# A change to a kernel

A Trainium2 kernel in raw Bass. Each change is traced through the code before it is run; then its result is given, and at the end why.

## The inputs

From the reference program:

~~~python
D_MODEL = 1024
BATCH = 1
SEQ = 256
DEPTH = 1
CHUNK = 64
Q_BLOCK = 128
DA_HEADS = 8
DA_HEAD_DIM = 64
SB_HEADS = 16
SB_HEAD_DIM = 64
DA_QK = DA_HEADS * DA_HEAD_DIM
DA_V = DA_HEADS * 2 * DA_HEAD_DIM
SB_W = SB_HEADS * SB_HEAD_DIM
IN_SIZES = (DA_QK, DA_QK, DA_QK, DA_QK, DA_V, SB_W, SB_W, SB_W, D_MODEL, D_MODEL)
IN_COLS = sum(IN_SIZES)
N_EXPERTS = 32
TOP_K = 4
D_EXPERT = D_MODEL
SWIGLU_LIMIT = 7.0
SWIGLU_ALPHA = 1.702
EXPERT_BLOCK = 256
EPS = 1e-6
kernel_name = "hybrid_diffattn_stickbreak_moe_adaln"
_drawn_inputs = setup_inputs
def setup_inputs(seed: int = 0) -> dict:
    key = jax.random.key(seed)
    ks = jax.random.split(key, 24)
    f32 = jnp.float32
    D, E, F = D_MODEL, N_EXPERTS, D_EXPERT
    nrm = lambda k, shape, s: jax.random.normal(k, shape, f32) * s
    return {
        "x": nrm(ks[0], (BATCH, SEQ, D), 1.0),
        "c": nrm(ks[1], (BATCH, D), 1.0),
        "w_ada": nrm(ks[2], (DEPTH, D, 6 * D), 0.5 * D ** -0.5),
        "b_ada": nrm(ks[3], (DEPTH, 6 * D), 0.02),
        "norm1_g": 1.0 + nrm(ks[4], (DEPTH, D), 0.02),
        "w_in": nrm(ks[5], (DEPTH, D, IN_COLS), D ** -0.5),
        "lam_q1": nrm(ks[6], (DEPTH, DA_HEAD_DIM), 0.1),
        "lam_k1": nrm(ks[7], (DEPTH, DA_HEAD_DIM), 0.1),
        "lam_q2": nrm(ks[8], (DEPTH, DA_HEAD_DIM), 0.1),
        "lam_k2": nrm(ks[9], (DEPTH, DA_HEAD_DIM), 0.1),
        "subln_g": 1.0 + nrm(ks[10], (DEPTH, 2 * DA_HEAD_DIM), 0.02),
        "w_pa": nrm(ks[11], (DEPTH, DA_V, D), DA_V ** -0.5),
        "w_pb": nrm(ks[12], (DEPTH, SB_W, D), SB_W ** -0.5),
        "w_o": nrm(ks[13], (DEPTH, D, D), D ** -0.5),
        "norm2_g": 1.0 + nrm(ks[14], (DEPTH, D), 0.02),
        "router_w": nrm(ks[15], (DEPTH, D, E), D ** -0.5),
        "router_b": nrm(ks[16], (DEPTH, E), 0.01),
        "w_gu": nrm(ks[17], (DEPTH, E, D, 2 * F), D ** -0.5),
        "b_gu": nrm(ks[18], (DEPTH, E, 2 * F), 0.02),
        "w_down": nrm(ks[19], (DEPTH, E, F, D), F ** -0.5),
        "b_down": nrm(ks[20], (DEPTH, E, D), 0.02),
        "final_g": 1.0 + nrm(ks[21], (D,), 0.02),
    }
def setup_inputs(seed=0):
    import zlib
    import numpy as np
    out = dict(_drawn_inputs(seed))
    spreads = {}
    factors = {'norm1_g': 3.512,
     'lam_q1': 4.032,
     'lam_k2': 8.0,
     'subln_g': 10.862,
     'b_gu': 8.0,
     'b_down': 34.804,
     'final_g': 20.578,
     'norm2_g': 3.26,
     'router_b': 4.493}
    for name, (base, spread) in spreads.items():
        noise = np.random.default_rng([zlib.crc32(name.encode()), seed]).standard_normal(out[name].shape)
        drawn = base * np.exp(spread * noise) if base else spread * noise
        out[name] = __import__('jax').numpy.asarray(drawn.astype(out[name].dtype))
    for name, factor in factors.items():
        out[name] = (out[name] * factor).astype(out[name].dtype)
    return out
~~~

## The kernel

This version passes the check below. Parts that the changes do not touch are left out, as marked.

~~~python
import math
from contextlib import ExitStack
import concourse.bass as bass
import numpy as np
from concourse import mybir
F32 = mybir.dt.float32
I32 = mybir.dt.int32
ALU = mybir.AluOpType
ACT = mybir.ActivationFunctionType
AX = mybir.AxisListType
P = 128
D = 1024
T = 256
KT = D // P
TT = T // P
DH = 64
DAH, SBH = 8, 16
CHUNKMASK = 64
NE, TOPK = 32, 4
EPS = 1e-6
LAM_INIT = 0.8 - 0.6 * math.exp(-0.3 * 0)
FAR = 1e30
LIMIT, ALPHA = 7.0, 1.702
CW = 512
ADA = 12
# ... lines 26 to 32 stand in the diff
VALUES = (4, 5, 10, 11)
CAP = 64
FCAP = 32
FURTHER_BLOCKS = (T - CAP) // FCAP
PAIRS = NE // 2
# ... lines 38 to 42 left out
        self.engine, self.sem, self.base, self.steps = engine, sem, 0, 0
    def then(self, instruction):
        instruction.then_inc(self.sem, 1)
        self.steps += 1
        self.engine.wait_ge(self.sem, self.base + self.steps)
    def start_at(self, base):
        self.base, self.steps = base, 0
def build(nc, x, c, w_ada, b_ada, norm1_g, w_in, lam_q1, lam_k1, lam_q2, lam_k2, subln_g, w_pa, w_pb, w_o,
          norm2_g, router_w, router_b, w_gu, b_gu, w_down, b_down, final_g, out):
    ctx = ExitStack()
    with ctx:
        def sb(name, shape, dt=F32):
            return ctx.enter_context(nc.sbuf_tensor(name, shape, dt))
        def sem(name):
            return ctx.enter_context(nc.semaphore(name))
        gu_ring = sb("gu_ring", [P, 16, 2048])
        down_ring = sb("down_ring", [P, 4, 2048])
        qkT = down_ring[:, :, :].rearrange("p s n -> p (s n)").rearrange("p (i b t) -> p i b t", i=2, b=16)
        v_sb = gu_ring[:, 8:10, :].rearrange("p i (t n) -> p i t n", t=TT)
        hT = gu_ring[:, 10, :].rearrange("p (k t) -> p k t", k=KT)
        g1b = gu_ring[:, 10, 0:D]
        g1diag = gu_ring[:, 10, D:2 * D].rearrange("p (k n) -> p k n", k=KT)
        gateT = gu_ring[:, 12:14, :].rearrange("p i (k t) -> p i k t", k=KT)
        oaT = gu_ring[:, 14, :].rearrange("p (k t) -> p k t", k=KT)
        obT = gu_ring[:, 15, :].rearrange("p (k t) -> p k t", k=KT)
        da_w = gu_ring[:, 15, 0:768].rearrange("p (b n) -> p b n", b=2)
        da_wT = gu_ring[:, 15, 768:1536].rearrange("p (b n) -> p b n", b=2)
        mergedT = gu_ring[:, 11, :].rearrange("p (k t) -> p k t", k=KT)
# ... lines 71 to 76 stand in the diff
            at[0] += n
            assert at[0] <= 5120
            return scratch[:, at[0] - n:at[0]]
        da_s = part(4 * 384).rearrange("p (b m n) -> p b m n", b=2, m=2)
        sb_q = part(2 * 384).rearrange("p (b n) -> p b n", b=2)
        rows = (scratch[:, at[0]:at[0] + CW], scratch[:, at[0] - 768:at[0] - 768 + CW], scratch[:, 0:CW])
        ada_sum = scratch[:, at[0]:at[0] + ADA_COLS]
        second_sum = scratch[:, at[0] + 2 * CW:at[0] + 4 * CW]
# ... lines 85 to 107 left out
        before = sb("before", [P, P])
# ... lines 109 to 116 left out
        bgu = sb("bgu", [P, NE, 16])
# ... lines 118 to 143 left out
        bank = [ctx.enter_context(nc.psum_tensor(f"bank{n}", [P, 512], F32)) for n in range(8)]
# ... lines 145 to 155 left out
        filled = sem("filled")
# ... lines 157 to 169 left out
        vec_ready = sem("vec_ready")
        lam_done = sem("lam_done")
        lam_exp = sem("lam_exp")
        sq_done = sem("sq_done")
        ms_ready = sem("ms_ready")
        root_ready = sem("root_ready")
        xn_ready = sem("xn_ready")
# ... lines 177 to 182 stand in the diff
        exp_ready = sem("exp_ready")
        w_ready = sem("w_ready")
        wT_done = sem("wT_done")
        wT_ready = sem("wT_ready")
# ... lines 187 to 221 left out
        bgu_done = sem("bgu_done")
# ... lines 223 to 266 left out
        def group_chunk(group, h):
            return gu_ring[:, group_slots(group)[h], :].rearrange("p (k n) -> p k n", n=CW)
        def wait_group(eng, group, h):
            chunk = 2 * group + h
            eng.wait_ge(slot_in[group_slots(group)[h]], (chunk // 8 + 1) * 16)
# ... lines 272 to 295 left out
        EMPTIED_HT = KT
        block = ctx.enter_context(nc.Block())
        @block.sync
        def _(sp):
            def load_gu(expert, half, j):
                first = 8 * half + 2 * j
                sp.dma_start(gu_ring[:, first:first + 2, :].rearrange("p r n -> p (r n)"),
                             w_gu[0, bass.ds(expert, 1), j * 2 * P:(j + 1) * 2 * P, :]
                             .rearrange("a (p r) n -> p (a r n)", r=2)).then_inc(slot_in[first], 16)
# ... lines 305 to 314 left out
            for a in range(2):
                for kt in range(KT):
                    if (a, kt) == (0, 2):
                        for rows_, src in ((slice(R_C, R_N1), c[0, :].rearrange("(r f) -> r f", f=P)),
# ... lines 319 to 322 left out
                            sp.dma_start(xn[rows_, 0, 0:P], src).then_inc(small_in, 16)
                    sp.dma_start(ada_chunk(kt, a), w_ada[0, kt * P:(kt + 1) * P, 0:ADA_COLS]
                                 .rearrange("p (q n) -> p q n", q=2)[:, :, a * CW:(a + 1) * CW]).then_inc((ada_in, ada_late)[a][kt], 16)
                for n in range(2):
                    load_group_chunk(n, a)
            for n, (w, g) in enumerate(GROUPS):
                if n < 2:
                    continue
                if n == len(GROUPS) - 1:
                    sp.wait_ge(sbpv_done, SBH)
                    for half in range(2):
                        sp.dma_start(y_sb[64 * half:64 * half + NE, :], b_down[0, :, half * 512:(half + 1) * 512]
# ... lines 335 to 337 left out
                    load_gu(1, 1, 0)
                if n >= 4:
                    former = GROUPS[n - 4]
                    if former[0] == "ada":
# ... lines 342 to 347 stand in the diff
                                 router_w[0, :, :].rearrange("(j p r) e -> p j (r e)", p=P, r=2)).then_inc(router_in, 16)
                    sp.dma_start(rb_sb[:], router_b[0:1, :]).then_inc(router_in, 16)
                for h in range(2):
                    slot = group_slots(n)[h]
                    if w == "ada":
                        kt, cols = 2 * (g % 4) + h, slice(g // 4 * ADA_COLS, (g // 4 + 1) * ADA_COLS)
                        sp.dma_start(gu_ring[:, slot, :], w_ada[0, kt * P:(kt + 1) * P, cols]).then_inc(slot_in[slot], 16)
                    else:
                        load_group_chunk(n, h)
            for j in range(4):
                if j == 2:
                    sp.wait_ge(merged_ready, 4)
                    for pair in (2, 3):
                        load_gu(1, 1, pair)
                if j < 3:
                    sp.wait_ge(filled, 2 * (len(FILL) - 3 + j))
                else:
                    sp.wait_ge(mixed_done, 4)
                load_gu(0, 0, j)
            sp.wait_ge(x1_ready, 4)
            sp.wait_ge(g2b_done, 1)
# ... lines 369 to 372 left out
            def load_gu_pair(item, half, j):
                if j == 0:
                    passes_made = sp.value_load(passes[0:1, 2, bass.ds(item - 1, 1)], min_val=1, max_val=T * TOPK // FCAP + 1)
                sp.wait_ge(gu_used, item * 8 + (2 * j - 14))
                if j == 0:
                    sp.wait_ge(f_gu_done, passes_made)
                load_gu(item, half, j)
            def load_down_half(item, a):
                sp.wait_ge(down_used, item * 2 + (a - 1))
# ... lines 382 to 385 left out
            sp.wait_ge(passes_ready, 1)
# ... lines 387 to 408 left out
            sp.wait_ge(down_used, 2 * NE - 1)
            sp.dma_start(fgb, final_g.partition_broadcast(P)).then_inc(fg_in, 16)
            for tt in range(TT):
                sp.wait_ge(out_ready, tt + 1)
                sp.dma_start(out[0, tt * P:(tt + 1) * P, :], xres[:, tt, :]).then_inc(out_done, 16)
            sp.wait_ge(out_done, 16 * TT)
# ... lines 415 to 444 left out
        def _(act):
            own = Order(act, act_own)
            A = nc.scalar.activation
            for row, a, b in ((R_LQ, lam_q1, lam_q2), (R_LK, lam_k1, lam_k2)):
                act.dma_start(xn[row:row + 1, 0, 0:DH], a[0:1, :]).then_inc(small_in, 16)
                act.dma_start(xn[row:row + 1, 0, DH:P], b[0:1, :]).then_inc(small_in, 16)
# ... lines 451 to 456 left out
            for tt in range(TT):
                A(hT[:, 4 * tt:4 * tt + 4, :], xres[:, tt, :].rearrange("p (k t) -> p k t", k=4), ACT.Square,
                  accum_out=stat[:, tt:tt + 1]).then_inc(sq_done, 1)
            act.wait_ge(ms_ready, 1)
            A(stat[:, 4:6], stat[:, 2:4], ACT.Sqrt).then_inc(root_ready, 1)
            act.wait_ge(lam_done, 1)
            for n in range(2):
                A(lam[:, n:n + 1], bank[(7, 4)[n]][:, 256:257], ACT.Exp).then_inc(lam_exp, 1)
            def copy_rows(part_):
                act.wait_ge(ada_summed, part_)
                A(rows[part_], bank[5][:, :], ACT.Copy).then_inc(rows_ready, 1)
            act.wait_ge(ada_first, 1)
            A(rows[0][:, 0:T], bank[5][:, 0:T], ACT.Copy).then_inc(rows_ready, 1)
            act.wait_ge(xT_done, 4)
            for kt in range(KT):
                if kt % 4 == 0:
# ... lines 473 to 479 stand in the diff
                if g >= 12:
# ... lines 481 to 488 stand in the diff
                A(dst, src, function, scale=scale).then_inc(emptied, 1)
            def differential(s):
                if s < DAH:
                    m = s % 2
                    for i in range(2):
                        for t in range(TT):
                            act.wait_ge(max_ready, 4 * s + 2 * i + t + 1)
                            span = slice(0, 128) if t == 0 else slice(128, 384)
                            A(da_s[:, i, m, span], da_s[:, i, m, span], ACT.Exp,
                              bias=smax[:, i, 2 * m + t:2 * m + t + 1],
                              accum_out=ssum[:, i, 2 * m + t:2 * m + t + 1]).then_inc(exp_ready, 1)
                if s >= 3:
# ... lines 501 to 504 left out
                    A(da_wT[:, h % 2, :], bank[6][:, 0:384], ACT.Copy).then_inc(wT_ready, 1)
# ... lines 506 to 515 left out
            A(osq[:], osq[:], ACT.Sqrt).then_inc(root_ready, 1)
            nc.scalar.preload_act_table(ACT.Sigmoid)
            def keep_and_stop(h):
# ... lines 519 to 522 left out
                A(sb_q[:, h % 2, :], z, ACT.Sigmoid, scale=-1.0).then_inc(beta_ready, 1)
                if h >= 3:
                    act.wait_ge(sbaT_done, h - 2)
                A(sb_s[:, h % 3, :], z, ACT.Sigmoid).then_inc(sigma_ready, 1)
            def turned(h):
# ... lines 528 to 530 left out
                A(sb_a[:, h % 3, :], bank[2 + h % 4][:, 0:384], ACT.Copy).then_inc(sbaT_ready, 1)
            for s in range(24):
                if s % 2 == 1 and s < 16:
                    empty(12 + s // 4, (s // 2) % 2, turn_gate(s // 2))
                elif s % 2 == 1:
                    half, h = (s - 16) // 4, (s // 2) % 2
                    act.wait_ge(filled, 2 * FILL["pa", half] + h + 1)
                    b = 4 * half + 2 * h
                    A(mergedT[:, b:b + 2, :].rearrange("p k t -> p (k t)"), bank[turn_pa(s // 2 - 8) % 2][:, :], ACT.Copy
                      ).then_inc(emptied, 1)
                if s in (7, 9, 11, 13):
                    n = (s - 7) // 2
                    act.wait_ge(oaT_done, n + 1)
                    A(oaT[:, 2 * n:2 * n + 2, :].rearrange("p k t -> p (k t)"), bank[turn_oaT(n) % 2][:, :], ACT.Copy,
                      scale=nsub[:, 0:1]).then_inc(emptied, 1)
                if s == 19:
                    for n in range(2):
                        act.wait_ge(g1b_done, n + 1)
                        A(g1b[:, n * 512:(n + 1) * 512], bank[turn_g1b(n) % 2][:, :], ACT.Copy).then_inc(emptied, 1)
# ... lines 550 to 556 left out
            A(g2b, bank[TURN_G2B % 2][:, :], ACT.Copy).then_inc(emptied, 1)
            for tt in range(TT):
# ... lines 559 to 562 left out
                A(xn[:, tt, :], xres[:, tt, :], ACT.Square, accum_out=stat[:, tt:tt + 1]).then_inc(sq_done, 1)
                act.wait_ge(ms_ready, 3 + tt)
                A(stat[:, 4 + tt:5 + tt], stat[:, 2 + tt:3 + tt], ACT.Sqrt).then_inc(root_ready, 1)
            for tt in range(TT):
                act.wait_ge(top_ready, tt + 1)
                A(r_b[:, tt, :], lg[:, tt, :], ACT.Exp, bias=small[:, tt:tt + 1]).then_inc(gexp_ready, 1)
            def copy_back(item):
                act.wait_ge(back_done, item + 2)
                A(back[:], bank[5][:, 0:T], ACT.Copy).then_inc(back_ready, 1)
# ... lines 572 to 580 left out
            def expert(item):
                count = further_count(act, item)
                act.wait_ge(g_done, item + 1)
                A(in_blocks(g_raw), by_fours(bank[0][:, :]), ACT.Copy).then_inc(raw_ready, 1)
                act.wait_ge(gmin_ready, item + 1)
                A(sig, g_sb, ACT.Sigmoid, scale=ALPHA).then_inc(sig_ready, 1)
                act.wait_ge(gu_used, item * 8 + 8)
                A(in_blocks(u_raw), by_fours(bank[1][:, :]), ACT.Copy).then_inc(raw_ready, 1)
# ... lines 589 to 591 left out
            def further(b, k):
                act.wait_ge(f_taken, k + 1)
                A(in_blocks(f_x), bank[4][:, 0:2 * P].rearrange("s (p r) -> s r p", r=2), ACT.Copy).then_inc(f_xraw, 1)
                act.wait_ge(f_back_done, k + 1)
                A(f_back, bank[5][:, 0:T], ACT.Copy).then_inc(f_back_ready, 1)
                act.wait_ge(f_gu_done, k + 2)
                A(in_blocks(g_raw), by_fours(bank[0][:, :]), ACT.Copy).then_inc(f_raw, 1)
                act.wait_ge(f_gmin, k + 1)
                A(sig[:, :, :, 0:FCAP], g_sb[:, :, :, 0:FCAP], ACT.Sigmoid, scale=ALPHA).then_inc(f_sig, 1)
# ... lines 601 to 607 left out
            def final_root(tt):
                act.wait_ge(ms_ready, 5 + tt)
                A(stat[:, 4 + tt:5 + tt], stat[:, 2 + tt:3 + tt], ACT.Sqrt, scale=1.0 / D).then_inc(root_ready, 1)
# ... lines 611 to 619 left out
        def _(dve):
            own = Order(dve, dve_own)
            V = nc.vector
            def root_mean(n, tiles_done):
                dve.wait_ge(sq_done, 2 * tiles_done)
                V.tensor_scalar(stat[:, 2:4], stat[:, 0:2], 1.0 / D, EPS, ALU.mult, ALU.add).then_inc(ms_ready, 1)
# ... lines 626 to 628 left out
            V.tensor_copy(vec[:], bank[7][:, 0:R_END]).then_inc(vec_ready, 1)
            dve.wait_ge(vec_ready, 1)
            V.tensor_tensor(lam[:, 3:4], vec[:, R_LQ:R_LQ + 1], vec[:, R_LK:R_LK + 1], ALU.mult).then_inc(vec_ready, 1)
            V.tensor_scalar(nsub[:], vec[:, R_SUB:R_SUB + 1], 1.0 - LAM_INIT, None, ALU.mult).then_inc(vec_ready, 1)
# ... lines 633 to 637 left out
            V.tensor_copy(c_cols, vec[:, R_C:R_C + KT].unsqueeze(2).to_broadcast([P, KT, 32])).then_inc(vec_ready, 1)
# ... lines 639 to 645 left out
            own.then(V.tensor_tensor(lam[:, 2:3], lam[:, 1:2], lam[:, 0:1], ALU.subtract))
            own.then(V.tensor_scalar(lam[:, 2:3], lam[:, 2:3], -LAM_INIT, None, ALU.add))
# ... lines 648 to 651 left out
            def first_norm(a):
# ... lines 653 to 655 left out
                own.then(V.tensor_tensor(of(mod[:, 0:16]), of(bank[7][:, 0:16]), of(vec[:, R_ADA:R_ADA + 16]), ALU.add))
                V.scalar_tensor_tensor(a1[:, 4 * a:4 * a + 4], mod[:, M_SC1 + 4 * a:M_SC1 + 4 * a + 4], 1.0,
                                       vec[:, R_N1 + 4 * a:R_N1 + 4 * a + 4], op0=ALU.add, op1=ALU.mult).then_inc(mod_ready, 1)
            first_norm(0)
            summed = second_sum.rearrange("p (q n) -> p q n", q=2)
            for kt in range(KT):
                dve.wait_ge(ada_late[kt], 16)
                c_col = vec[:, R_C + kt:R_C + kt + 1]
                if kt == 0:
                    last = V.tensor_scalar(summed, ada_chunk(kt, 1), c_col, None, ALU.mult)
                else:
                    dve.wait_ge(ada_second, kt)
# ... lines 668 to 676 stand in the diff
                for h in range(2):
                    kt, group = 2 * (g % 4) + h, POS["ada", g]
                    wait_group(dve, group, h)
                    chunk, c_col = gu_ring[:, group_slots(group)[h], :], vec[:, R_C + kt:R_C + kt + 1]
                    if kt == 0:
                        last = V.tensor_scalar(ada_sum, chunk, c_col, None, ALU.mult)
                    else:
# ... lines 684 to 691 stand in the diff
                own.then(V.reciprocal(srec[:, b, :], ssum[:, b, :]))
                own.then(V.tensor_scalar(srec[:, b, 2:4], srec[:, b, 2:4], lam[:, 2:3], None, ALU.mult))
                for t in range(TT):
                    V.tensor_scalar(da_s[:, b, 0, SPAN[t]], da_s[:, b, 0, SPAN[t]], srec[:, b, t:t + 1], None,
# ... lines 696 to 700 left out
                for t in range(TT):
                    last = V.scalar_tensor_tensor(da_w[:, b, SPAN[t]], da_s[:, b, 1, SPAN[t]],
                                                  srec[:, b, 2 + t:3 + t], da_s[:, b, 0, SPAN[t]],
                                                  op0=ALU.mult, op1=ALU.add)
# ... lines 705 to 708 left out
            for s in range(DAH + 4):
# ... lines 710 to 713 left out
                if s < DAH:
                    m = s % 2
                    for i in range(2):
# ... lines 717 to 719 left out
                        V.scalar_tensor_tensor(da_s[:, i, m, :], dist[:], -(2.0 ** (-8.0 * (s - m + i + 1) / DAH)),
                                               bank[2 + i][:, 0:384], op0=ALU.mult, op1=ALU.add
# ... lines 722 to 726 left out
                if s >= 4:
                    h = s - 4
                    dve.wait_ge(pv_done, h + 1)
                    V.tensor_copy(oa[:, :, h * P:(h + 1) * P],
# ... lines 731 to 736 stand in the diff
            dve.wait_ge(xT_done, 4)
            own.then(V.tensor_tensor(sqv, oav, oav, ALU.mult))
            own.then(V.tensor_reduce(osq[:], sqv, AX.X, ALU.add))
            V.tensor_scalar(osq[:], osq[:], 1.0 / (2 * DH), EPS, ALU.mult, ALU.add).then_inc(ms_ready, 1)
# ... lines 741 to 751 left out
            for pair in range(SBH // 2 + 2):
# ... lines 753 to 757 left out
                if pair == 0:
                    dve.wait_ge(cols_done, ADA_PARTS + 1)
                    own.then(V.tensor_tensor(mod[:, 16:48], bank[7][:, 16:48], vec[:, R_ADA + 16:R_ADA + 48], ALU.add))
                    V.scalar_tensor_tensor(a2[:], mod[:, M_SC2:M_SC2 + 8], 1.0, vec[:, R_N2:R_N2 + 8],
                                           op0=ALU.add, op1=ALU.mult).then_inc(mod_ready, 1)
                if pair == SBH // 2:
                    dve.wait_ge(filled, 2 * FILL["in", 15] + 2)
# ... lines 765 to 767 left out
                if pair >= 2:
                    dve.wait_ge(sbpv_done, 2 * pair - 2)
                    V.tensor_copy(obT[:, pair - 2, :], bank[6 + pair % 2][:, 0:T]).then_inc(obT_ready, 1)
# ... lines 771 to 781 left out
            dve.wait_ge(emptied, EMPTIED_HT + turn_gate(7) + 1)
            for half in range(2):
                dve.wait_ge(emptied, EMPTIED_HT + turn_pa(2 * half + 1) + 1)
                own.then(V.tensor_tensor(mergedT[:, 4 * half:4 * half + 4, :], mergedT[:, 4 * half:4 * half + 4, :],
                                         gateT[:, 0, 4 * half:4 * half + 4, :], ALU.mult))
            for n in range(4):
                blk = slice(2 * n, 2 * n + 2)
                dst = mergedT[:, blk, :].rearrange("p k t -> p (k t)")
                dve.wait_ge(filled, 2 * FILL["pb", 0] + n + 1)
                own.then(V.tensor_tensor(tmp[:, n % 2, :], bank[2 + n][:, :],
                                         gateT[:, 1, blk, :].rearrange("p k t -> p (k t)"), ALU.mult))
                V.tensor_tensor(dst, dst, tmp[:, n % 2, :], ALU.add).then_inc(merged_ready, 1)
# ... lines 794 to 796 left out
            V.tensor_tensor(shift[:], shift[:], bank[1][:, KT * NE:(KT + 1) * NE], ALU.add).then_inc(shift_ready, 1)
            dve.wait_ge(shift_ready, 1)
            def route(tt):
# ... lines 800 to 812 left out
                V.tensor_tensor(sel[:, tt, :], sel[:, tt, :], r_a[:, tt, :], ALU.add).then_inc(sel_ready, 1)
                dve.wait_ge(sel_ready, tt + 1)
            def add_mixed(n):
                tt, cols = n // 2, slice((n % 2) * 512, (n % 2 + 1) * 512)
# ... lines 817 to 820 left out
                V.tensor_tensor(xres[:, tt, cols], xres[:, tt, cols], tmp[:, n % 2, :], ALU.add).then_inc(x1_ready, 1)
# ... lines 822 to 884 left out
            def add_given(item):
                for n in range(4):
                    tt, half = n // 2, n % 2
                    cols = slice(half * 512, (half + 1) * 512)
# ... lines 889 to 934 left out
            def further(expert, b, k):
# ... lines 936 to 963 left out
                for n in range(4):
                    tt, half = n // 2, n % 2
                    cols = slice(half * 512, (half + 1) * 512)
                    dve.wait_ge(f_given, k * 4 + (n + 1))
                    V.tensor_tensor(xres[:, tt, cols], xres[:, tt, cols], bank[n][:, :], ALU.add).then_inc(f_added, 1)
# ... lines 969 to 981 left out
            for tt in range(TT):
                dve.wait_ge(sq_done, 6 + 2 * tt)
                V.scalar_tensor_tensor(stat[:, 2 + tt:3 + tt], osq[:, 2 * tt:2 * tt + 1], D * EPS, osq[:, 2 * tt + 1:2 * tt + 2],
                                       op0=ALU.add, op1=ALU.add).then_inc(ms_ready, 1)
# ... lines 986 to 991 left out
        def _(pe):
            M = nc.tensor.matmul
# ... lines 994 to 1000 left out
            pe.wait_ge(vec_ready, 2)
# ... lines 1002 to 1005 left out
            def ada_products(kt, chunk):
                for q in range(4):
                    last = M(bank[5][32 * q:32 * q + 32, 0:T], c_cols[:, kt, :], chunk[:, q // 2, q % 2 * T:(q % 2 + 1) * T],
                             start=kt == 0, stop=kt == KT - 1, skip_group_check=True)
                return last
# ... lines 1011 to 1017 left out
            def ada_columns(part_):
                pe.wait_ge(rows_ready, part_ + 1)
                for q in (0, 2):
                    in_pairs = 4 * part_ + q in (M_SH2 // 4, M_SC2 // 4)
                    for blk in range(4):
                        cols = slice(16 * part_ + 4 * q + blk, 16 * part_ + 4 * q + blk + 5, 4)
                        first = 2 * P * (blk // 2) + blk % 2
# ... lines 1025 to 1027 left out
            pe.wait_ge(vec_ready, 4)
            for kt in range(4):
                pe.wait_ge(ada_in[kt], 16)
                ada_products(kt, ada_chunk(kt, 0))
            pe.wait_ge(xn_ready, 2)
            pe.wait_ge(lam_exp, 2)
            for kt in range(KT):
                for tt in range(TT):
                    last = nc.tensor.transpose(bank[kt // 2][:, (kt % 2) * T + tt * P:(kt % 2) * T + (tt + 1) * P],
                                               xn[:, tt, kt * P:(kt + 1) * P], ident[:])
                if kt % 2:
                    last.then_inc(xT_done, 1)
            for kt in range(4, KT):
                pe.wait_ge(ada_in[kt], 16)
                last = ada_products(kt, ada_chunk(kt, 0))
            last.then_inc(ada_first, 1)
            pe.wait_ge(rows_ready, 1)
            for blk in range(2):
                columns = bank[7][:, 0:16].rearrange("p (q h c n) -> p q h c n", q=2, h=2, n=2)[:, :, 0, :, blk]
                last = M(columns, rows[0][:, blk * P:(blk + 1) * P], first_of.rearrange("p (q c) -> p q c", q=2),
                         start=True, stop=True)
            last.then_inc(cols_done, 1)
            def take_turn(turn):
                pe.wait_ge(emptied, EMPTIED_HT + max(0, turn - 1))
                return bank[turn % 2]
            def project(g, h, b, turn):
                group = POS["in", g]
# ... lines 1055 to 1078 stand in the diff
                        for i in range(2):
                            part = slice(64 * i, 64 * i + 64)
                            q, k = qkT[part, 0, 4 * m + blk, :], qkT[part, 0, 8 + 4 * m + blk, :]
                            if n == 0:
                                M(bank[2 + i][:, 0:128], q[:, 0:P], k[:, 0:P], start=True, stop=True)
                            else:
                                M(bank[2 + i][:, 128:384], q[:, P:T], k, start=True, stop=True).then_inc(scores_done, 1)
# ... lines 1086 to 1093 left out
                if s >= 4:
# ... lines 1095 to 1098 left out
                    dst, wt = bank[4], da_wT[:, h % 2, :]
                    cols = slice(h * P, (h + 1) * P)
                    M(dst[:, 0:128], wt[:, 0:P], v_sb[:, 0, 0, cols], start=True, stop=True)
                    M(dst[:, 128:256], wt[:, P:2 * P], v_sb[:, 0, 0, cols], start=True, stop=False)
                    M(dst[:, 128:256], wt[:, 2 * P:3 * P], v_sb[:, 0, 1, cols], start=False, stop=True).then_inc(pv_done, 1)
            def project_rows(g, a):
                wait_group(pe, POS["in", g], a)
                for h in range(2):
                    dst = bank[((0, 1), (4, 6))[g][h]]
                    for b in range(2):
                        for kt in range(4 * a, 4 * a + 4):
                            if g == 0 and h == 0 and b == 0:
                                pe.wait_ge(emptied, max(2, kt + 1))
                            last = M(dst[:, b * T:(b + 1) * T],
                                     group_chunk(POS["in", g], a)[:, kt % 4, (2 * h + b) * P:(2 * h + b + 1) * P],
                                     hT[:, kt, :], start=kt == 0 and b == 0, stop=kt == KT - 1 and b == 1,
                                     skip_group_check=True)
                    if a == 1:
                        last.then_inc(filled, 1)
# ... lines 1118 to 1120 left out
            for blk in range(8):
                last = M(bank[7][:, 4 + blk + 4 * (blk // 4):5 + blk + 4 * (blk // 4)], second_sum[:, blk * P:(blk + 1) * P],
                         ones[:, 0:1], start=True, stop=True)
            last.then_inc(cols_done, 1)
            for g in range(2):
# ... lines 1126 to 1133 stand in the diff
                    if (g, h) == (7, 0):
                        ada_rows(1)
                    if (g, h) == (7, 1):
                        ada_columns(1)
                if g == 3:
                    pe.wait_ge(bgu_in, 16)
                    for n in range(4):
                        last = nc.tensor.transpose(bank[6][:, n * P:(n + 1) * P], bgu_rows[:, n:4 * P:4], ident[:])
                    last.then_inc(bgu_done, 1)
# ... lines 1143 to 1148 stand in the diff
                if pair >= 2:
                    pe.wait_ge(sbaT_ready, 2 * pair - 2)
                for n in range(2):
                    for i in range(2):
# ... lines 1153 to 1155 left out
                        if n == 0:
                            M(z[:, 0:128], q[:, 0:P], k[:, 0:P], start=True, stop=True)
                        else:
                            M(z[:, 128:384], q[:, P:T], k, start=True, stop=True).then_inc(z_done, 1)
# ... lines 1160 to 1165 left out
            def heads_values(pair):
# ... lines 1167 to 1173 left out
                for n in range(2):
                    for i in range(2):
                        h = 2 * pair + i
                        dst = bank[6 + pair % 2][64 * i:64 * i + 64, :]
                        a, cols = sb_a[:, h % 3, :], slice(h * DH, (h + 1) * DH)
                        if n == 0:
                            M(dst[:, 0:256], v_sb[:, 1, 0, cols], a[:, 0:256], start=True, stop=False,
                              skip_group_check=True)
                        else:
                            M(dst[:, 128:256], v_sb[:, 1, 1, cols], a[:, 256:384], start=False, stop=True,
                              skip_group_check=True).then_inc(sbpv_done, 1)
# ... lines 1185 to 1193 left out
            def branch_block(group, h, b, src, dst):
# ... lines 1195 to 1197 left out
                if b:
                    last.then_inc(filled, 1)
            for s in range(24):
                half, b = s // 2, s % 2
                if s in (8, 10, 12, 14):
                    n = (s - 8) // 2
                    pe.wait_ge(oa_ready, 1)
                    dst = take_turn(turn_oaT(n))
# ... lines 1206 to 1216 left out
                else:
                    group, turn = POS["pa", (half - 8) // 2], turn_pa(half - 8)
                    if b == 0:
                        take_turn(turn)
                        for h in range(2):
                            wait_group(pe, group, h)
# ... lines 1223 to 1230 left out
            for half in range(2):
                group = POS["pb", half]
                for h in range(2):
                    wait_group(pe, group, h)
                for n in range(4):
                    branch_block(group, n // 2, n % 2, obT, bank[2 + 2 * half + n // 2])
                if half == 0:
                    pe.wait_ge(diag_ready, 2 * KT)
                    dst = take_turn(TURN_G2B)
# ... lines 1240 to 1244 left out
                    dst = take_turn(TURN_G2B + 1)
                    M(dst[:, 0:KT * NE], ones[:], shifted.rearrange("p k e -> p (k e)"), start=True, stop=True)
                    M(dst[:, KT * NE:(KT + 1) * NE], ones[0:1, :], rb_sb[:], start=True, stop=True).then_inc(shift_done, 1)
            def mix(tt, half, kts):
                dst = bank[(0, 1, 6, 7)[2 * tt + half]]
                for kt in kts:
                    last = M(dst[:, :], mergedT[:, kt, tt * P:(tt + 1) * P],
                             group_chunk(POS["o", half], kt // 4)[:, kt % 4, :], start=kt == 0, stop=kt == KT - 1,
                             skip_group_check=True)
                return last
            def transpose_x1(tt, half, b):
                pe.wait_ge(x1_ready, 2 * tt + half + 1)
                for n in range(4):
                    first = half * 512 + (n // 2) * 2 * P + n % 2
# ... lines 1259 to 1323 left out
            def give(item):
                pe.wait_ge(y_ready, item + 2)
                pe.wait_ge(back_ready, item + 2)
                for n in range(4):
                    tt, a = n // 2, n % 2
                    rows_ = slice(64 * a, 64 * a + 64)
# ... lines 1330 to 1378 left out
            def further(expert, half, fills, k):
                pe.wait_ge(xraw_ready, expert + 2)
                pe.wait_ge(f_onehot, (expert + k) * 2 + 2)
                for tt in range(TT):
                    for q in range(4):
                        last = M(bank[4][FCAP * q:FCAP * (q + 1), 0:2 * P], f_pick[:, tt, :],
                                 xn[:, tt, q * 2 * P:(q + 1) * 2 * P], start=tt == 0, stop=tt == TT - 1,
                                 skip_group_check=True)
# ... lines 1387 to 1420 left out
                for n in range(4):
                    tt, a = n // 2, n % 2
                    rows_ = slice(64 * a, 64 * a + 64)
# ... lines 1424 to 1457 left out
~~~

## The check

Each version is built for the chip and then run in the instruction-level simulator with its race detector on. The run must end, and the outputs must be finite and agree with the reference within bounds. A version can fail by a data race, a semaphore race, a deadlock, NaN or inf, wrong values, a read of memory that it has not written, or a refusal by the build. The simulator fills memory that was never written with NaN and refuses most reads of bytes that still belong to an earlier tile.

## Change 1, to the kernel above

~~~diff
--- before.py
+++ after.py
@@ -26,7 +26,9 @@
 ADA_COLS = 2048
 ADA_PARTS = 3
 GROUPS = ([("in", g) for g in range(3)]
-          + [group for g in range(3, 11) for group in (("in", g), ("ada", g + 1))] + [("in", g) for g in range(11, 16)]
+          + [("in", 3), ("ada", 4), ("in", 4), ("in", 5), ("ada", 5), ("ada", 6)]
+          + [group for g in range(6, 10) for group in (("in", g), ("ada", g + 1))]
+          + [("in", 10), ("in", 11), ("ada", 11)] + [("in", g) for g in range(12, 16)]
           + [(w, half) for w in ("pa", "pb", "o") for half in range(2)])
 POS = {group: n for n, group in enumerate(GROUPS)}
 FILL = {group: n for n, group in enumerate(group for group in GROUPS if group[0] != "ada")}
@@ -71,6 +73,8 @@
         oa = gu_ring[:, 11, :].rearrange("p (t n) -> p t n", t=TT)
         xres = sb("xres", [P, TT, D])
         xn = sb("xn", [P, TT, D])
+        h_sums = xn[:, :, :].rearrange("p a (i k t) -> p (a i) k t", i=2, k=4)
+        w_sums = gu_ring[:, 12:15, :].rearrange("p i (k n) -> p i k n", k=4)
         scratch = sb("scratch", [P, 5120])
         at = [0]
         def part(n):
@@ -177,6 +181,10 @@
         xT_done = sem("xT_done")
         mod_ready = sem("mod_ready")
         emptied = sem("emptied")
+        h_sums_ready = sem("h_sums_ready")
+        w_sums_ready = sem("w_sums_ready")
+        value_products = sem("value_products")
+        values_added = sem("values_added")
         scores_done = sem("scores_done")
         scores_ready = sem("scores_ready")
         max_ready = sem("max_ready")
@@ -342,6 +350,8 @@
                         sp.wait_ge(ada_read, 2 * (former[1] - 4) + 2)
                     else:
                         sp.wait_ge(filled, 2 * FILL[former] + 2)
+                        if former[0] == "in" and former[1] in VALUES:
+                            sp.wait_ge(w_sums_ready, 4 * (former[1] // 6) + 4)
                 if n == 4:
                     sp.dma_start(bgu_rows, b_gu[0, :, :].rearrange("e (x f) -> (e x) f", f=4 * P)).then_inc(bgu_in, 16)
                     sp.dma_start(rw_sb[:].rearrange("p (j r) e -> p j (r e)", r=2),
@@ -473,7 +483,16 @@
                     act.wait_ge(mod_ready, kt // 4 + 1)
                 A(hT[:, kt, :], bank[kt // 2][:, (kt % 2) * T:(kt % 2 + 1) * T], ACT.Identity,
                   scale=a1[:, kt:kt + 1], bias=mod[:, M_SH1 + kt:M_SH1 + kt + 1]).then_inc(emptied, 1)
+            def value_copy(branch, n):
+                act.wait_ge(value_products, 6 * branch + (1, 3, 5, 5)[n])
+                tt, half = (0, 1, 0, 1)[n], (0, 1, 1, 0)[n]
+                A(v_sb[:, branch, tt, half * CW:(half + 1) * CW], bank[2 if n == 1 else 0][:, :], ACT.Copy
+                  ).then_inc(emptied, 1)
             def empty(g, h, turn):
+                if g in VALUES:
+                    for n in ((0,), (1,), (2, 3), ())[2 * (g % 2) + h]:
+                        value_copy(g // 6, n)
+                    return
                 act.wait_ge(filled, 2 * FILL["in", g] + h + 1)
                 branch, n = g // 6, g % 6
                 src, scale, function = bank[(4, 6)[h] if g == 1 else turn % 2][:, :], 1.0, ACT.Copy
@@ -481,8 +500,6 @@
                     b = 4 * (g % 2) + 2 * h
                     dst = gateT[:, (g - 12) // 2, b:b + 2, :].rearrange("p k t -> p (k t)")
                     function = ACT.Sigmoid
-                elif g in VALUES:
-                    dst = v_sb[:, branch, h, (n - 4) * CW:(n - 3) * CW]
                 else:
                     dst = qkT[:, branch, 4 * n + 2 * h:4 * n + 2 * h + 2, :].rearrange("p b t -> p (b t)")
                     scale = DH ** -0.5 if n < 2 else 1.0
@@ -668,9 +685,43 @@
                     last = V.scalar_tensor_tensor(summed, ada_chunk(kt, 1), c_col, summed, op0=ALU.mult, op1=ALU.add)
                 last.then_inc(ada_second, 1)
             first_norm(1)
-            dve.wait_ge(bgu_done, 1)
-            V.tensor_copy(bgu[:].rearrange("p e (x j) -> p j e x", j=4),
-                          bank[6][:, :].rearrange("p (j e x) -> p j e x", j=4, x=4)).then_inc(vec_ready, 1)
+            def h_quarter(tt, half):
+                return hT[:, 4 * half:4 * half + 4, tt * P:(tt + 1) * P]
+            dve.wait_ge(emptied, EMPTIED_HT)
+            own.then(V.tensor_tensor(h_sums[:, 0, :, :], h_quarter(1, 0), h_quarter(1, 1), ALU.add))
+            own.then(V.tensor_tensor(h_sums[:, 1, :, :], h_sums[:, 0, :, :], h_quarter(0, 0), ALU.subtract))
+            V.tensor_tensor(h_sums[:, 2, :, :], h_quarter(0, 0), h_quarter(1, 0), ALU.subtract).then_inc(h_sums_ready, 1)
+            V.tensor_tensor(h_sums[:, 3, :, :], h_quarter(0, 1), h_sums[:, 1, :, :], ALU.subtract).then_inc(h_sums_ready, 1)
+            def sum_weights(branch, n):
+                left, right = POS["in", 6 * branch + 4], POS["in", 6 * branch + 5]
+                if n == 0:
+                    if branch:
+                        dve.wait_ge(filled, 2 * FILL["in", 5] + 2)
+                    wait_group(dve, left, 0)
+                    wait_group(dve, right, 0)
+                    last = V.tensor_tensor(w_sums[:, 0, :, :], group_chunk(right, 0), group_chunk(left, 0), ALU.subtract)
+                elif n == 1:
+                    wait_group(dve, right, 1)
+                    dve.wait_ge(w_sums_ready, 4 * branch + 1)
+                    last = V.tensor_tensor(group_chunk(right, 0), group_chunk(right, 1), group_chunk(right, 0), ALU.subtract)
+                elif n == 2:
+                    last = V.tensor_tensor(w_sums[:, 1, :, :], group_chunk(right, 1), w_sums[:, 0, :, :], ALU.subtract)
+                else:
+                    wait_group(dve, left, 1)
+                    dve.wait_ge(w_sums_ready, 4 * branch + 3)
+                    last = V.tensor_tensor(w_sums[:, 2, :, :], group_chunk(left, 1), w_sums[:, 1, :, :], ALU.subtract)
+                last.then_inc(w_sums_ready, 1)
+            def add_values(branch, n):
+                tt, half = ((0, 0), (1, 1), (1, 1), (0, 1), (1, 0))[n]
+                if n < 4:
+                    dve.wait_ge(value_products, 6 * branch + (2, 4, 5, 6)[n])
+                else:
+                    dve.wait_ge(filled, 2 * FILL["in", 6 * branch + 5] + 2)
+                dve.wait_ge(emptied, EMPTIED_HT + 12 * branch + 8 + (1, 2, 2, 3, 4)[n])
+                if n == 2:
+                    dve.wait_ge(values_added, 5 * branch + 2)
+                dst = v_sb[:, branch, tt, half * CW:(half + 1) * CW]
+                V.tensor_tensor(dst, dst, bank[(1, 3, 0, 2, 3)[n]][:, :], ALU.add).then_inc(values_added, 1)
             def ada_products(g):
                 if g == 8:
                     dve.wait_ge(ada_summed, 1)
@@ -684,8 +735,18 @@
                         dve.wait_ge(ada_read, 2 * (g - 4) + h)
                         last = V.scalar_tensor_tensor(ada_sum, chunk, c_col, ada_sum, op0=ALU.mult, op1=ALU.add)
                     last.then_inc(ada_read, 1)
-            for g in range(4, 7):
-                ada_products(g)
+            ada_products(4)
+            for n in range(4):
+                sum_weights(0, n)
+            dve.wait_ge(bgu_done, 1)
+            V.tensor_copy(bgu[:].rearrange("p e (x j) -> p j e x", j=4),
+                          bank[6][:, :].rearrange("p (j e x) -> p j e x", j=4, x=4)).then_inc(vec_ready, 1)
+            ada_products(5)
+            for n in range(2):
+                add_values(0, n)
+            ada_products(6)
+            for n in range(2, 5):
+                add_values(0, n)
             SPAN = [slice(0, 128), slice(128, 384)]
             def combine(h):
                 b = h % 2
@@ -731,6 +792,11 @@
                                   bank[4][:, 0:256].rearrange("p (t n) -> p t n", t=TT)).then_inc(pv_read, 1)
                 if s % 2 == 1 and s < DAH + 2:
                     ada_products(7 + s // 2)
+                if s in (7, 8):
+                    for n in (0, 1) if s == 7 else (2, 3):
+                        sum_weights(1, n)
+                for n in {9: (0, 1), 10: (2, 3), 11: (4,)}.get(s, ()):
+                    add_values(1, n)
             dve.wait_ge(pv_read, DAH)
             oav = oa.rearrange("p t (h n) -> p (t h) n", n=P)
             sqv = xn[:, :, :].rearrange("p t (h n) -> p (t h) n", n=P)
@@ -1055,24 +1121,59 @@
                 dst = bank[turn % 2]
                 if b == 0:
                     take_turn(turn)
+                    if h == 0 and g - 1 in VALUES:
+                        pe.wait_ge(emptied, EMPTIED_HT + 2 * g)
+                        pe.wait_ge(values_added, 5 * (g // 6) - 2)
                     for n in range(2):
                         wait_group(pe, group, n)
-                if g in VALUES:
-                    for kt in range(KT) if b == 0 else ():
-                        last = M(dst[:, :], hT[:, kt, h * P:(h + 1) * P], group_chunk(group, kt // 4)[:, kt % 4, :],
-                                 start=kt == 0, stop=kt == KT - 1)
-                        if kt == KT - 1:
-                            last.then_inc(filled, 1)
-                    return
                 cols = slice((2 * h + b) * P, (2 * h + b + 1) * P)
                 for kt in range(KT):
                     last = M(dst[:, b * T:(b + 1) * T], group_chunk(group, kt // 4)[:, kt % 4, cols],
                              hT[:, kt, :], start=kt == 0, stop=kt == KT - 1)
                 if b:
                     last.then_inc(filled, 1)
+            def values(branch, product):
+                left, right = POS["in", 6 * branch + 4], POS["in", 6 * branch + 5]
+                hs, ws = (lambda n: h_sums[:, n, :, :]), (lambda n: w_sums[:, n, :, :])
+                rows_, cols, into, first, last = (
+                    (hT[:, 0:4, 0:P], group_chunk(left, 0), 0, True, False),
+                    (hT[:, 4:8, 0:P], group_chunk(left, 1), 1, True, True),
+                    (hs(0), ws(0), 2, True, False),
+                    (hs(2), group_chunk(right, 0), 3, True, False),
+                    (hs(1), ws(1), 0, False, True),
+                    (hs(3), group_chunk(right, 1), 2, False, True),
+                    (hT[:, 4:8, P:T], ws(2), 3, False, True))[product]
+                if product < 2:
+                    take_turn(12 * branch + 8 + product)
+                    wait_group(pe, left, product)
+                if product == 2:
+                    pe.wait_ge(filled, 2 * FILL["in", 6 * branch + 4])
+                    pe.wait_ge(h_sums_ready, 2)
+                    pe.wait_ge(w_sums_ready, 4 * branch + 1)
+                if product == 3:
+                    pe.wait_ge(w_sums_ready, 4 * branch + 2)
+                if product == 4:
+                    pe.wait_ge(w_sums_ready, 4 * branch + 3)
+                    pe.wait_ge(emptied, EMPTIED_HT + 12 * branch + 9)
+                if product == 5:
+                    pe.wait_ge(emptied, EMPTIED_HT + 12 * branch + 10)
+                if product == 6:
+                    pe.wait_ge(w_sums_ready, 4 * branch + 4)
+                    pe.wait_ge(values_added, 5 * branch + 2)
+                for k in range(4):
+                    done = M(bank[into][:, :], rows_[:, k, :], cols[:, k, :], start=first and k == 0, stop=last and k == 3,
+                             skip_group_check=True)
+                    if k == 0 and product == 2:
+                        done.then_inc(filled, 2)
+                if product < 6:
+                    done.then_inc(value_products, 1)
+                else:
+                    done.then_inc(filled, 2)
             def differential(s):
                 if s < DAH:
                     blk, m = s // 2, s % 2
+                    if s == 0:
+                        pe.wait_ge(values_added, 5)
                     if s >= 1:
                         pe.wait_ge(scores_ready, 2 * s)
                     for n in range(2):
@@ -1126,8 +1227,12 @@
                 project_rows(g, 1)
             for g in range(2, 12):
                 for h in range(2):
-                    for b in range(2):
-                        project(g, h, b, 2 * g + h)
+                    if g in VALUES:
+                        for product in ((0, 1), (2, 3), (4, 5), (6,))[2 * (g % 2) + h]:
+                            values(g // 6, product)
+                    else:
+                        for b in range(2):
+                            project(g, h, b, 2 * g + h)
                     s = 2 * (g - 6) + h
                     if 0 <= s < DAH + 4:
                         differential(s)
@@ -1143,6 +1248,7 @@
             def heads_z(pair):
                 if pair == 0:
                     pe.wait_ge(scores_ready, 2 * DAH)
+                    pe.wait_ge(values_added, 10)
                 if pair == 1:
                     pe.wait_ge(pv_read, DAH)
                     pe.wait_ge(rows_ready, ADA_PARTS)
~~~

### Trace

1. Hunks in order.
- GROUPS: new load order around in 4/5 and in 10/11.
- New views: `h_sums` over all of xn; `w_sums` over gu_ring 12 to 14.
- Four semaphores: h_sums_ready, w_sums_ready, value_products, values_added.
- SP: refill of a VALUES group also waits w_sums_ready.
- ScalarE: `value_copy` replaces the v_sb copy in `empty`.
- VectorE: h sums, `sum_weights`, `add_values`; the bgu copy moves later; calls are added in the head loop at s=7 to 11.
- PE: `values` with seven products into banks 0 to 3; waits in `project`, `differential`, `heads_z`.

2. Is the algebra right? Let A be hT quarters (tt, k half) and B be group chunks (left = in 4 or 10, right = in 5 or 11). h_sums: S1=A21+A22, S2=S1-A11, S3=A11-A21, S4=A12-S2. w_sums: [0]=B12-B11=T1; right chunk 0 becomes T3=B22-B12; [1]=B22-T1=T2; [2]=B21-T2=-T4. Banks: 0 gets A11·B11, then +S2·T2; 1 gets A12·B21; 2 gets S1·T1, then +S4·B22; 3 gets S3·T3, then -A22·T4.
Outputs: (0,0)=bank0 early + bank1 = C11. (1,1)=bank2 early + bank3 early + bank0 late = C22. (0,1)=bank0 late + bank2 late = C12. (1,0)=bank0 late + bank3 late = C21. All four match the Winograd form, and the fp32 cost is only a few extra roundings.

3. GROUPS. Count: 3+6+8+3+4+6=30, as before (3+16+5+6). Positions: ada4 4, in4 5, in5 6, ada5 7, ada6 8, in6 9, ada7 10, up to in10 17, in11 18, ada11 19, in12 20. Order within "in" is unchanged, so FILL is unchanged.

4. Do the `filled` totals hold? Groups 0 to 3 give 8. Product 2's first matmul adds 2, giving 10 = 2*4+2; product 6 adds 2, giving 12 = 2*5+2. The Trainium skill says matmuls complete in program order, so the 10 certifies that products 0 and 1 have read left. Left chunks are also read by `sum_weights`, last at n=3; SP requires `4 * (former[1] // 6) + 4`, which is 4 for g=4,5 and 8 for g=10,11. Refills are closed.

5. Do the `emptied` totals hold? hT gives 8, turns 0 to 7 give 16, value copies give 17 to 20: four per branch, as the former four copies. Branch 1 starts at 8+20=28. `take_turn(8)` needs 15 (turn 6, bank 0) and `take_turn(9)` needs 16 (bank 1). Good.

6. PSUM reuse. Product 4 accumulates into bank 0 after 17, so copy 0 is done. Product 5 into bank 2 needs 18, so copy 1 is done. Product 6 into bank 3 needs values_added 2, so add 1 has read bank 3. `start` occurs once per bank (products 0 to 3, k=0), so written bits stay set for the second half. The skill allows a synchronised read in mid group. Next user of banks 0/1 is project(6,0,0): emptied 20 and values_added 3, so add 2 has read bank 0. Banks 2/3: `differential(0)` waits values_added 5, and `heads_z(0)` waits 10.

7. Branch 1, banks 2/3 held scores of s=7, read by VectorE. Product 2 does not wait scores_ready 16. Is it ordered? It waits w_sums_ready 5, raised by `sum_weights(1, 0)`, issued at the end of VectorE's s=7 after both score reads. VectorE is strict FIFO and, per the skill, the next op starts only when the pipe empties, barring unheld starts. Lines 722 to 726 are unseen. The chain through one in-order engine is good for these reads.

8. `h_sums` bytes. xn was last read by the PE transposes; VectorE waits emptied 8, which follows xT_done. The next writer is `sqv`, after add_values(1,4) at s=11, which waits filled for in 11 and so product 6. S2 reads S1 after `own.then`; S4 likewise. Where bgu_rows lives is left out, so an overlap with xn or gu_ring 12 to 14 cannot be settled.

9. `w_sums` bytes. gateT and oaT write them only after products of g=12 or later. Branch 1's n=0 waits filled 12 before rewriting, so branch 0's PE readers are finished. In-place n=1 waits `4 * branch + 1`, so n=0 has read right chunk 0. n=3 waits for n=2. Right chunk 1 reaches PE without a slot wait, but through w_sums_ready, raised after VectorE waited for it. Operands are SBUF fp32 [128,4,512] on every side, legal.

10. Deadlock, branch 0. VectorE: ada 4 (pos 4), sums need pos 5 and 6, freed by in 1 and in 2 on PE with no need of later VectorE work. Then bgu_done, ada 5 (after in 3). Adds 0,1 need products 2 and 4, which need w_sums 1 and 2: already raised. ada 6 needs ada_read 2. Adds 2 to 4 need products 5, 6 and `filled` 12; product 6 needs values_added 2, raised before. pos 9 and 10 need filled 10, 12 and w_sums 4. No cycle.

11. Deadlock, branch 1. Sums at s=7 need in 11 at pos 18, freed by ada_read 12 (ada 9, done at s=5), and in 10 freed by in 8. VectorE s=8 needs pv_done 5, from PE's differential(8), which follows products 0 and 1 only. Product 4 runs after differential(9) and needs w_sums 7, raised at s=8. Adds 0,1 at s=9 need products 8 and 10, issued before differential(9); product 6 needs values_added 7, met there. pos 21 needs filled 22 and w_sums 8. It drains.

12. Readers of v_sb: branch 0 pv is behind values_added 5, branch 1 behind 10; each add waits the copy that wrote its quarter (1, 2, 2, 3, 4). Add 2 also waits add 1.

13. Is any bank touched by two engines at once? Add 2 reads bank 0 after product 5 count and emptied 18; copies 2 and 3 read the same bank 0 after the same product count, giving 19 and 20. ScalarE and VectorE may therefore read bank 0 together, unordered. Memory contents do not change, so it is no read-write race; the skill nevertheless says that on silicon two engines reading one bank and quadrant collide. Whether the simulator's detector counts two reads is not shown.

14. The bgu copy. Moved behind the sums, it still precedes VectorE's head loop, hence any weights that later reach bank 6. vec_ready order is kept.

15. Weighing. Algebra, counts, refills and cycles close. The riskiest access is the shared read of bank 0 in step 13, with no write in it; the riskiest write, product 6 on bank 3, is closed by `pe.wait_ge(values_added, 5 * branch + 2)`. A pass is expected; if not, a PSUM bank conflict is the likeliest failure.

Verdict before the run: it passes the check (chance of passing: 73 in 100).

### Result

The version failed with a data race.

~~~text
PsumBankConflict: PSUM bank conflict (core 0): DVE READ(bank0) and the earlier Activation READ(bank0) both use PSUM bank 0, partitions 0-31, and nothing orders them: the earlier instruction is Activation instruction #33 and engine DVE is only synchronized with Activation instructions through #31.
Prior Instruction I-725 : ACT Activation wait:S[value_products]>=5 out=[dt.float32@gu_ring_set+17408:[[32768, 128], [1, 512]]] in=[dt.float32@bank0_set:[[512, 128], [1, 512]], 0, 1, 0] func=ActivationFunctionType.Copy  update:S[emptied]++1
Current Instruction I-1241 : DVE TensorTensor wait:S[values_added]>=2 out=[dt.float32@gu_ring_set+17920:[[32768, 128], [1, 512]]] in=[dt.float32@gu_ring_set+17920:[[32768, 128], [1, 512]], dt.float32@bank0_set:[[512, 128], [1, 512]]] op=AluOpType.add  update:S[values_added]++1
~~~

## Trying a fix

Step 13 found it. DVE's I-1241 is `add_values(0, 2)`, reading bank 0; Activation's #33 (I-725) is `value_copy(0, 3)`. DVE is synchronized through #31, copy 1. A repair must put add 2 behind copies 2 and 3, in both branches.

~~~diff
--- before.py
+++ after.py
@@ -718,5 +718,5 @@
                 else:
                     dve.wait_ge(filled, 2 * FILL["in", 6 * branch + 5] + 2)
-                dve.wait_ge(emptied, EMPTIED_HT + 12 * branch + 8 + (1, 2, 2, 3, 4)[n])
+                dve.wait_ge(emptied, EMPTIED_HT + 12 * branch + 8 + (1, 2, 4, 3, 4)[n])
                 if n == 2:
                     dve.wait_ge(values_added, 5 * branch + 2)
~~~

Add 2 now waits for emptied 20, or 32 in branch 1, so both copies of bank 0 end first. Copies 2 and 3 need value_products 5 or 11 and no later add; add 3 already needed copy 2, directly before copy 3, so no new cycle appears. Adds 0, 1, 3 and 4 share no unordered read with ScalarE. What remains is a hidden fault in branch 1, where overlaps with left-out lines were not yet reached. A pass is likely. Chance of passing: 82 in 100.

The patched version passed the check.

The run confirms the one changed entry: both branches pass with add 2 behind both copies of bank 0, though nothing was run on a chip. The patch cures the fault and gives up the overlap of add 2 with copies 2 and 3. "A repair must put add 2 behind copies 2 and 3" is too strong: add 2 could instead come first, or take its operand from the quarter of `v_sb` that copy 2 wrote.

## Why change 1 failed

The rule is the PSUM page's of the Trainium skill: guard PSUM by bank and quadrant, because two engines there at once collide, reads against reads included. Before the change, ScalarE alone emptied the value banks, one `empty` per turn, and `take_turn` kept PE off a bank until it was emptied; VectorE did not read the values out of them. The change added VectorE as a second reader of late bank 0.

A chip would be harmed when the reads overlap: the page reports status 1004 and mostly wrong data for a ScalarE read with a VectorE read.

The trace in hindsight. Step 13 had the exact pair and the counts, then let it go with "Memory contents do not change, so it is no read-write race". That clause is true, and the step itself cites the collision of two reads; but the page also says that colliding readers mostly get wrong data, so unchanged memory is no comfort.

Step 15 then weighed an unordered pair as a mere risk below a pass. The third entry of `(1, 2, 2, 3, 4)` decided it: no other wait that add 2 makes reaches the two late copies. The patched version changes that entry alone and passes.

Rechecked against the printed code, these counts hold: positions 17 and 18 for in 10 and in 11 in step 3, `w_sums_ready` 4 and 8 in step 4, and `emptied` 17 to 20 in step 5.

To carry over. When two different engines access one PSUM bank and quadrant, check that a semaphore orders the two accesses, whether they read or write. Two reads that wait only for the same matmul count are not ordered against each other.
